# A change to a kernel

A Trainium2 kernel in raw Bass. Each change is traced through the code before it is run; then its result is given, and at the end why.

## The inputs

From the reference program:

~~~python
D_MODEL = 1024
BATCH = 1
SEQ = 256
DEPTH = 1
SSD_INNER = 2 * D_MODEL
SSD_HEAD_DIM = 64
SSD_HEADS = SSD_INNER // SSD_HEAD_DIM
SSD_GROUPS = 8
SSD_HEADS_PER_GROUP = SSD_HEADS // SSD_GROUPS
SSD_STATE = 128
SSD_CONV = 4
SSD_CHUNK = 128
SSD_CONV_DIM = SSD_INNER + 2 * SSD_GROUPS * SSD_STATE
SC_WIDTH = D_MODEL
SC_KERNEL = 3
N_EXPERTS = 64
TOP_K = 8
N_EXPERT_GROUPS = 8
TOPK_EXPERT_GROUPS = 4
D_EXPERT = 256
ROUTED_SCALE = 2.5
MOE_BLOCK = 128
LN_EPS = 1e-5
RMS_EPS = 1e-5
ALPHA = (2.0 * DEPTH) ** 0.25
BETA = (8.0 * DEPTH) ** -0.25
_IN_SIZES = (SSD_INNER, SSD_CONV_DIM, SSD_HEADS, SC_WIDTH, SC_WIDTH, SC_WIDTH, D_MODEL, D_MODEL)
IN_COLS = int(sum(_IN_SIZES))
IN_SPLITS = [int(v) for v in np.cumsum(_IN_SIZES)[:-1]]
DEPTH_2 = 2
HEAD_DIM = 64
FOX_HEADS = 8
FOX_WIDTH = FOX_HEADS * HEAD_DIM
POOL_GROUPS = 4
POOL_WINDOWS = (2, 4, 8, 16)
POOL_WIDTH = D_MODEL - FOX_WIDTH
POOL_GROUP_DIM = POOL_WIDTH // POOL_GROUPS
Q_BLOCK = 128
DECAY_LORA = 64
def setup_inputs(seed=0):
    out = dict(first_inputs(seed))
    for name, value in second_inputs(seed + 1).items():
        if name != "x":
            out[name + "_2"] = value
    return out
def setup_inputs(seed=0):
    import zlib
    import numpy as np
    out = dict(_drawn_inputs(seed))
    spreads = {}
    factors = {'ssd_conv_b': 8.0,
     'ssd_D': 7.569,
     'ssd_norm_w': 2.861,
     'hy_q_gain_2': 4.024,
     'hy_k_gain_2': 4.089,
     'rw_k_k_2': 6.462,
     'rw_ln_b_2': 6.932}
    for name, (base, spread) in spreads.items():
        noise = np.random.default_rng([zlib.crc32(name.encode()), seed]).standard_normal(out[name].shape)
        drawn = base * np.exp(spread * noise) if base else spread * noise
        out[name] = __import__('jax').numpy.asarray(drawn.astype(out[name].dtype))
    for name, factor in factors.items():
        out[name] = (out[name] * factor).astype(out[name].dtype)
    return out
~~~

## The kernel

This version passes the check below. Parts that the changes do not touch are left out, as marked.

~~~python
from contextlib import ExitStack
import numpy as np
import concourse.bass as bass
from concourse import mybir
from concourse.alu_op_type import AluOpType as ALU
ACT = mybir.ActivationFunctionType
F32 = mybir.dt.float32
F32R = mybir.dt.float32r
BF16 = mybir.dt.bfloat16
I32 = mybir.dt.int32
AX = mybir.AxisListType.X
P = 128
T = 256
D = 1024
# ... lines 15 to 31 left out
        self.flag, self.limit, self.after, self.items, self.adds = flag, limit, after, [], 0
# ... lines 33 to 54 left out
    def branch(self, flag, limit, after=()):
# ... lines 56 to 86 left out
    def act(self, after, out, in_, func=ACT.Copy, **kw):
# ... lines 88 to 90 left out
    def ts(self, after, out, a, s1, op0, s2=None, op1=ALU.bypass, **kw):
# ... lines 92 to 113 left out
def flat(x):
# ... lines 115 to 117 left out
    for y in x or ():
        yield from flat(y)
# ... lines 120 to 128 left out
class Core:
    def __init__(self, nc, ctx, ins):
# ... lines 131 to 139 left out
        self.banks = [Bank(ctx.enter_context(nc.psum_tensor(f"ps{i}", [P, 512], F32))) for i in range(8)]
# ... lines 141 to 151 left out
    def load(self, out, in_, after=(), queue=None):
# ... lines 153 to 184 left out
class Stream:
# ... lines 186 to 196 left out
        self.before = [()] * len(at)
# ... lines 198 to 243 left out
        _, place, part, group = s.key
# ... lines 245 to 260 left out
    def split(self, s, engine=None):
        core, last = self.core, s.hi_prev
        engine = engine or self.lo_engines[s.index % len(self.lo_engines)]
        s.lo = self.lo[s.place]
        a = core.act.act([s.landed, last.done if last else []], s.hi[:, 0:s.n], s.raw[:, 0:s.n])
# ... lines 266 to 295 left out
KINDS = dict(f=iter(FIXED_PAIRS), s=iter(SOLOS), p=iter(PAIRS), q=iter(QUADS))
# ... lines 297 to 330 left out
def plan():
# ... lines 332 to 334 left out
    def pair(key, mat, m0, nk=8, split=True):
        add(key, [(mat, P * k, m0 + P * m) for k in range(nk) for m in range(2)], split)
# ... lines 337 to 361 left out
    for i in range(8):
        add(("ssd_out", i), [("w_ssd_out", P * k, P * m) for k in range(8 * (i % 2), 8 * (i % 2) + 8) for m in (i - i % 2, i - i % 2 + 1)])
# ... lines 364 to 450 left out
def layer(S, keys, x, evac, banks, nk=8, steps=2, half=None):
    K = S.core
    hi, lo, ready = x
    mts = {}
    mine = {}
    for key in keys:
        tiles = list(enumerate(S.find(key).tiles))
        n = len(tiles) // 2
        mine[key] = tiles if half is None else tiles[n * half:n * (half + 1)]
        for _, (mat, _, m0) in mine[key]:
            mts.setdefault((mat, m0), len(mts))
    for key in keys:
        s = S.find(key) if half else S.take(key)
        nt = len(mine[key])
        for n, (t, (mat, k0, m0)) in enumerate(mine[key]):
            mt, k = mts[mat, m0], k0 // P
            pairno, odd = divmod(mt, 2)
            first, last = k == 0 and odd == 0, k == nk - 1
            if first:
                bank = banks[K.turn % len(banks)]
                K.turn += 1
            after = [s.ready if n == 0 else [], bank.free if first else [], ready[k]]
            o = bank[:, T * odd:T * (odd + 1)]
            w = slice(TILE * t, TILE * (t + 1))
            if s.split:
                tok = K.pe.mm(after, (o, s.hi[:, w], hi[:, k, :], first, False), (o, s.hi[:, w], lo[:, k, :], False, False),
                              (o, s.lo[:, w], hi[:, k, :], False, last))
            else:
                tok = K.pe.mm(after, (o, s.raw[:, w], hi[:, k, :], first, last))
            if n == nt - 1:
                s.done.append(tok)
            if last and (odd == 1 or mt == len(mts) - 1):
                bank.free = evac(pairno, bank, tok)
            if S.late and n == nt // 4:
                S.look(s, S.lead)
            if (n + 1) % max(1, nt // steps) == 0:
                yield
def weave(main, side, per, jobs=()):
    jobs = iter(jobs)
    for _ in main:
        for _ in range(per):
            next(side, None)
        for job in jobs:
            job()
            break
    return side
def chained(*gens):
    for gen in gens:
        yield from gen
def drain(*gens):
    for gen in gens:
        for _ in gen:
            pass
def halves(ap):
    return ap.rearrange("p (i t) -> p i t", i=2)
def split_x(K, xh, xl, k, x32, after, eng=None):
# ... lines 507 to 509 left out
class InverseRoot:
    def __init__(self, K, bank, eps):
        self.K, self.bank, self.eps = K, bank, eps
# ... lines 513 to 515 left out
    def add(self, ready, tile, first, last):
        b = self.bank
        self.done = self.K.pe.mm([ready, b.free if first else []], *[
            (b[:, i:i + 1], tile[:, P * i:P * (i + 1)], self.K.c["mean"][:, 0:1], first and i == 0, last) for i in range(2)])
# ... lines 520 to 524 left out
        K, b = self.K, self.bank
# ... lines 526 to 529 left out
        K, b = self.K, self.bank
        t = K.pe.mm([t, b.free], *[(b[:, P * i:P * (i + 1)], self.cols[:, i:i + 1].to_broadcast([P, P]), K.c["ident"][:, :], i == 0, True) for i in range(2)])
        return b[:, 0:T], t
def layer_norm(K, src, ready, sq, bm, bv, sq_free, out, dst=None, mean=None, gain=None):
# ... lines 534 to 549 left out
        _, gmean, bg, tile, spare = gain
# ... lines 551 to 567 left out
def modulation(K, S, i, share=False):
    s = S.take(("ada", i))
    sums = []
    for h in range(2):
        j = s.tiles[8 * h][1] // P
        w, a = s.raw[:, D * h:D * (h + 1)], K.acc[:, j:j + 1]
        if share and h:
            t = K.pool.tt([s.ready, K.t_csil, K.prod_free], K.prod[:, :], w, K.csil[:, :], ALU.mult)
            s.done.append(t)
            t = K.act.act([t], K.prod[:, :], K.prod[:, :], accum_out=a)
            K.prod_free = [t]
        else:
            t = K.dve.do([s.ready, K.t_csil, K.ada_last],
                         lambda e, w=w, a=a: e.tensor_tensor_reduce(K.scr[:, :], w, K.csil[:, :], 1.0, 0.0, ALU.mult, ALU.add, a))
            K.ada_last = [t]
            s.done.append(t)
        sums.append((j, a, t))
        yield
    for j, a, t in sums:
        plus = 1.0 if j // 8 in (1, 4) else 0.0
        K.mod_ready[j] = K.dve.stt([t, K.t_par], K.mod[:, j:j + 1], a, plus, K.par[:, C_BADA + j:C_BADA + j + 1], ALU.add, ALU.add)
def first_block(K, S):
# ... lines 590 to 599 left out
    K.csil = csil = K.buf("csil", A + 64, [P, D])
# ... lines 601 to 611 left out
    K.scr = K.buf("scr", A + 115, [P, D], BF16)
    yb = ch = K.buf("yb", A + 100, [P, 8, T])
    gate = K.buf("gate", A + 108, [P, 2, 2, T])
    xf = K.buf("xf", A + 16, [P, 8, T])
    sq = K.buf("sq", A + 24, [P, 8, T])
    K.prod = K.buf("prod", A + 96, [P, D])
    K.prod_free = []
    t_x = K.load(xf[:, :, :], K.ins["xT"].rearrange("p (j t) -> p j t", t=T))
    setup(K)
    par, t_par, ident = K.par, K.t_par, K.c["ident"]
    K.t_csil = K.load(csil[:, :], K.ins["c"].to_broadcast([P, D]))
    S.issue(1)
    t_mask = K.load(mask[:, :], K.cst("mask"), queue=act)
    K.t_csil = act.act([K.t_csil], csil[:, :], csil[:, :], ACT.Silu)
    t = dve.tt([t_x], sq[:, 0:4, :], xf[:, 0:4, :], xf[:, 4:8, :], ALU.add)
    t = dve.tt([t], sq[:, 4:6, :], sq[:, 0:2, :], sq[:, 2:4, :], ALU.add)
    t = t_sum = pe.mm([t, K.t_cst], *[(B[0][:, 0:T], K.c["mean"][:, :], sq[:, 4 + i, :], i == 0, i == 1) for i in range(2)])
    made = [dve.tt([t], xf[:, j, :], xf[:, j, :], B[0][:, 0:T], ALU.subtract) for j in range(8)]
    mods = [modulation(K, S, j, True) for j in range(8)]
    S.lead = 1
    root = InverseRoot(K, B[7], 0)
    root.squares(xf, made, sq, [t_sum])
    next(mods[0])
    t = root.columns()
    next(mods[0])
    r, t = root.row(t)
    rs = K.buf("rs", A + 92, [P, T])
    drain(mods[0])
    t_r = B[7].free = [dve.copy([t], rs[:, :], r)]
    h_ready = []
    for j in range(8):
        x = xf[:, j, :]
        t = dve.tt([t_r], x, x, rs[:, :], ALU.mult)
        t = dve.ts([t, K.mod_ready[8 + j], K.mod_ready[j]], x, x, K.mod[:, 8 + j:9 + j], ALU.mult, K.mod[:, j:j + 1], ALU.add)
        a = dve.copy([t], h_hi[:, j, :], x)
        h_ready.append([a, dve.tt([a], h_lo[:, j, :], x, h_hi[:, j, :].bitcast(F32), ALU.subtract)])
        s = S.take(("sc_ch", j))
        if j < 7:
            drain(mods[j + 1])
        else:
            S.lead, S.late = HIS, 1
            S.ahead(S.find(("B", 0)).index + 1)
        tiles = [(B[m // 2][:, T * (m % 2):T * (m % 2 + 1)], slice(TILE * m, TILE * (m + 1))) for m in range(16)]
        for m, (o, w) in enumerate(tiles):
            first = j == 0 and m % 2 == 0
            pe.mm([s.ready[0], h_ready[j], made if m == 0 else t_r if m == 14 else []],
                  (o, s.hi[:, w], h_hi[:, j, :], first, False), (o, s.hi[:, w], h_lo[:, j, :], False, False))
        done = [pe.mm([s.ready], (o, s.lo[:, w], h_hi[:, j, :], False, j == 7)) for o, w in tiles]
        s.done.append(done[15])
    h = (h_hi, h_lo, h_ready)
    for i in range(4):
        B[i].free = [act.act([done[2 * i + 1], K.prod_free], ch[:, 2 * i:2 * i + 2, :], halves(B[i][:, :]))]
    ch_made = []
    for i in range(4):
        o, b = ch[:, 2 * i:2 * i + 2, :], B[4 + i]
        b.free = [dve.tt([done[9 + 2 * i], B[i].free], o, halves(b[:, :]), o, ALU.mult)]
        ch_made.append(b.free)
    t_dt = []
    dt_raw = []
    def evac_dt(_, bank, done):
        t = act.act([done, t_par], dt[:, :], bank[0:32, 0:T], ACT.Identity, bias=par[0:32, C_DTB:C_DTB + 1])
        dt_raw.append(t)
        return [t]
    def steps_dt():
        d = dt[:, :]
        u, p, z, z2 = (tmp[0:32, i, :] for i in range(4))
        t = dve.stt([dt_raw], u, d, -1.0, d, ALU.mult, ALU.min)
        t = act.act([t], u, u, ACT.Exp)
        ta = act.act([t_par], K.small[0:32, 0:1], par[0:32, C_ALOG:C_ALOG + 1], ACT.Exp)
        yield
        t = dve.ts([t], z, u, 2.0, ALU.add)
        t = dve.recip([t], z, z)
        t = dve.tt([t], z, z, u, ALU.mult)
        t = dve.tt([t], z2, z, z, ALU.mult)
        yield
        t = dve.ts([t], p, z2, 2.0 / 17, ALU.mult)
        for c in (15, 13, 11, 9, 7, 5, 3):
            t = dve.stt([t], p, p, 2.0 / c, z2, ALU.add, ALU.mult)
        yield
        t = dve.stt([t], p, p, 2.0, z, ALU.add, ALU.mult)
        t = dve.stt([t], d, d, 0.0, p, ALU.max, ALU.add)
        t1 = dve.ts([t, ta], dA[:, :], d, K.small[0:32, 0:1], ALU.mult, -1.0, ALU.mult)
# ... lines 694 to 699 stand in the diff
                   *[(b[:, 64 + 32 * i:96 + 32 * i], Acs[:, P * i:P * (i + 1)]) for i in range(2)])
        t4 = dve.copy([tt], dtT[:, :, :], b[:, 0:64].rearrange("p (i h) -> p i h", i=2))
        t5 = dve.copy([tt], AcsT[:, :, :], b[:, 64:128].rearrange("p (i h) -> p i h", i=2))
        b.free = [t4, t5]
        t_dt.append([t3, t4, t5])
        yield
    dense = [B[0], B[1], B[2]]
    drain(layer(S, ["dt"], h, evac_dt, dense, steps=1))
    late = []
    def silu_late():
        for made, o, t in late:
            made.append(act.act([t], o, o, ACT.Silu))
        late.clear()
    def conv(dst, tile0, made):
        def evac(pairno, bank, done):
            t, js = [], (2 * pairno, 2 * pairno + 1)
            src = [bank[:, T * i:T * (i + 1)] for i in range(2)]
            for i, j in enumerate(js):
                f = tile0 + j
                t.append(act.act([done, t_par], dst[:, j, :], src[i], ACT.Identity, bias=par[:, C_CONVB + f:C_CONVB + f + 1],
                                 scale=par[:, C_CONVW + 96 + f:C_CONVW + 97 + f]))
            silu_late()
            for n in range(1, 4):
                for i, j in enumerate(js):
                    k = C_CONVW + 32 * (3 - n) + tile0 + j
                    o = dst[:, j, n:T]
                    t[i] = dve.stt([t] if n == 1 else [t[i]], o, src[i][:, 0:T - n], par[:, k:k + 1], o, ALU.mult, ALU.add)
            late.extend((made, dst[:, j, :], t[i]) for i, j in enumerate(js))
            return t
        return evac
    B_made, C_made, xs_made = [], [], []
    side = weave(layer(S, [("B", i) for i in range(4)], h, conv(Bm, 16, B_made), dense, steps=1), steps_dt(), 1)
    weave(layer(S, [("C", i) for i in range(4)], h, conv(Cm, 24, C_made), dense, steps=1), side, 1)
    drain(side)
    drain(layer(S, [("xs", i) for i in range(8)], h, conv(xs, 0, xs_made), dense))
    silu_late()
    y_made = [None] * 16
    def ssd():
        bT, bC, bR, bY = B[3], B[4], [B[5], B[6]], B[7]
        xT_made, xT_free, CB_made, CB_free = {}, {}, {}, {}
        E_free, sc_free = {}, {}
        def group(g):
            q = g % 2
            tt = pe.tr([bT.free, xs_made[2 * g], xs_made[2 * g + 1], K.t_cst], ident,
                       *[(bT[:, T * i + P * f:T * i + P * (f + 1)], xs[:, 2 * g + f, P * i:P * (i + 1)])
                         for i in range(2) for f in range(2)])
            tc = pe.mm([bC.free, B_made[g], C_made[g]],
                       (bC[:, 0:T], Bm[:, g, 0:P], Cm[:, g, :], True, True),
                       (bC[:, T:384], Bm[:, g, P:T], Cm[:, g, P:T], False, True))
            t = dve.tt([tt, t_dt, xT_free.get(g - 2)], xT[:, q, :, :].rearrange("p i (h d) -> p i h d", h=4),
                       bT[:, :].rearrange("p (i h d) -> p i h d", i=2, h=4),
                       dtT[:, :, 4 * g:4 * g + 4].unsqueeze(3).to_broadcast([P, 2, 4, 64]), ALU.mult)
            bT.free = [t]
            xT_made[g] = [t, tt]
            t = dve.tt([tc, t_mask, CB_free.get(g - 2)], CBm[:, q, :], bC[:, 0:384], mask[:, :], ALU.mult)
            bC.free = [t]
            CB_made[g] = [t]
        def decay(n):
            r, h0, bank = n % 2, 2 * n, bR[n % 2]
            tr = pe.mm([bank.free, t_dt], *[(bank[:, T * j:T * (j + 1)], ident[0:32, h0 + j:h0 + j + 1].to_broadcast([32, P]),
                                             Acs[:, :], j == 0, True) for j in range(2)])
            te = []
            for j in range(2):
                te.append(act.act([tr, E_free.get(n - 2)], E[:, r, j, 0:T], bank[:, T * j:T * (j + 1)], ACT.Relu, scale=-1.0,
                                  bias=AcsT[:, 0, h0 + j:h0 + j + 1]))
                te.append(act.act([tr, E_free.get(n - 2)], E[:, r, j, T:384], bank[:, T * j + P:T * (j + 1)], ACT.Relu,
                                  scale=-1.0, bias=AcsT[:, 1, h0 + j:h0 + j + 1]))
            bank.free = te
            E_made[n] = act.act([te], E[:, r, :, :], E[:, r, :, :], ACT.Exp, scale=-1.0)
        def score(n):
            r, g = n % 2, n // 2
            t = dve.tt([E_made[n], CB_made[g], sc_free.get(n - 2)], sc[:, r, :, :], E[:, r, :, :],
                       CBm[:, g % 2, :].unsqueeze(1).to_broadcast([P, 2, 384]), ALU.mult)
            E_free[n] = [t]
            CB_free.setdefault(g, []).append(t)
            sc_made[n] = [t]
        def output(n):
            r, g, i = n % 2, n // 2, n % 2
            calls = []
            for st in range(2):
                for j in range(2):
                    o = bY[64 * j:64 * (j + 1), 0:T] if st == 0 else bY[64 * j:64 * (j + 1), P:T]
                    w_ = xT[:, g % 2, st, P * i + 64 * j:P * i + 64 * (j + 1)]
                    calls.append((o, w_, sc[:, r, j, 0:T] if st == 0 else sc[:, r, j, T:384], st == 0, st == 1))
            ty = pe.mm([bY.free, sc_made[n], xT_made[g]], *calls)
            sc_free[n] = [ty]
            xT_free.setdefault(g, []).append(ty)
            t = dve.stt([ty, xT_made[g]], xs[:, n, :], xs[:, n, :], par[:, C_D + n:C_D + n + 1], bY[:, 0:T], ALU.mult, ALU.add)
            bY.free = [t]
            y_made[n] = t
        E_made, sc_made = {}, {}
        group(0)
        yield
        decay(0)
        yield
        for n in range(16):
            if n + 1 < 16:
                decay(n + 1)
            score(n)
            yield
            if n:
                output(n - 1)
                yield
            if n % 2 == 0 and n + 2 < 16:
                group(n // 2 + 1)
                yield
        output(15)
        yield
    side = ssd()
    u_ready, u_made = [], []
    st = dict(tmp_free=[t_dt])
    def conv3(f):
        if f < 8:
            o, i = tmp[:, f % 2, :], f // 2
            a = dve.ts([ch_made[i], st["tmp_free"]], o, ch[:, f, :], par[:, C_SCW + 16 + f:C_SCW + 17 + f], ALU.mult)
            for k in (1, 2):
                w = C_SCW + 8 * (2 - k) + f
                a = dve.stt([a], o[:, k:T], ch[:, f, 0:T - k], par[:, w:w + 1], o[:, k:T], ALU.mult, ALU.add)
            u_made.append(a)
    def evac_b(i):
        def evac(_, bank, done):
            a = dve.tt([done, u_made, st["tmp_free"]], tmp[:, 2:4, :], halves(bank[:, :]), tmp[:, 0:2, :], ALU.mult)
            for n in range(2):
                u_ready.append(split_x(K, s_hi, s_lo, 2 * i + n, tmp[:, 2 + n, :], [a], pool))
# ... lines 824 to 836 stand in the diff
    for i in range(4):
        weave(layer(S, [("sc_b", i)], h, evac_b(i), dense, steps=4), side, 1, jobs(8 + i))
        conv3(2 * i + 2)
        conv3(2 * i + 3)
    yb_made = [None] * 8
    def evac_sc(i):
        def evac(_, bank, done):
            yb_made[2 * i] = yb_made[2 * i + 1] = t = act.act([done, u_made], yb[:, 2 * i:2 * i + 2, :], halves(bank[:, :]))
            return [t]
        return evac
    for i in range(4):
        weave(layer(S, [("sc_out", i)], (s_hi, s_lo, u_ready), evac_sc(i), dense, steps=4), side, 1, jobs(12 + i))
    ga = K.buf("ga", A + 48, [P, 8, T])
    ga_made = [None] * 8
    gate_free = [[], []]
    def evac_gb(i):
        def evac(_, bank, done):
            q = i % 2
            t = act.act([done, gate_free[q]], gate[:, q, :, :], halves(bank[:, :]), ACT.Tanh, scale=0.5)
            t2 = pool.ts([t], gate[:, q, :, :], gate[:, q, :, :], 0.5, ALU.mult, 0.5, ALU.add)
            o = yb[:, 2 * i:2 * i + 2, :]
            t2 = pool.tt([t2, yb_made[2 * i]], o, o, gate[:, q, :, :], ALU.mult)
            yb_made[2 * i] = yb_made[2 * i + 1] = t2
            gate_free[q] = [t2]
            return [t]
        return evac
    def evac_ga(i):
        def evac(_, bank, done):
            o = ga[:, 2 * i:2 * i + 2, :]
            t = act.act([done, yb_made], o, halves(bank[:, :]), ACT.Tanh, scale=0.5)
            t2 = pool.ts([t], o, o, 0.5, ALU.mult, 0.5, ALU.add)
            ga_made[2 * i] = ga_made[2 * i + 1] = t2
            return [t]
        return evac
    for i in range(4):
        weave(layer(S, [("gb", i)], h, evac_gb(i), dense, steps=4), side, 1, jobs(16 + i))
    for i in range(2):
        weave(layer(S, [("ga", i)], h, evac_ga(i), dense, steps=4), side, 1)
    drain(side, st["mod"])
    tz = K.buf("tz", A + 32, [P, 2, 2, T])
    sqz = K.buf("sqz", A + 36, [P, 2, 2, T])
    yn = K.buf("yn", A + 40, [P, 2, T])
    r8 = K.buf("r8", A + 42, [P, 8, 2])
    K.prod = K.buf("prod2", A + 44, [P, D])
    y_hi = K.buf("y_hi", A + 68, [P, 16, T], F32R)
    y_lo = K.buf("y_lo", A + 84, [P, 16, T], F32R)
    tz_free, sq_free, sq_made, g_made, r_made = [[y_made], [y_made]], [[y_made], [y_made]], {}, [], {}
    ms, rb = B[3], [B[4], B[5]]
    y_ready = []
    yn_free = [[y_made, K.prod_free], [y_made]]
    def evac_z(g):
        def evac(_, bank, done):
            q, y = g % 2, xs[:, 2 * g:2 * g + 2, :]
            t = act.act([done, tz_free[q]], tz[:, q, :, :], halves(bank[:, :]), ACT.Silu)
            t2 = dve.tt([t, y_made], y, y, tz[:, q, :, :], ALU.mult)
            tz_free[q] = [t2]
            g_made.append(t2)
            sq_made[g] = act.act([t2, sq_free[q]], sqz[:, q, :, :], y, ACT.Square)
            return [t]
        return evac
    def mean_square(g):
        q = g % 2
        sq_free[q] = st["ms"] = pe.mm([sq_made[g], ms.free if g == 0 else []],
                                      *[(ms[:, 2 * g + i:2 * g + i + 1], sqz[:, q, f, P * i:P * (i + 1)], K.c["mean"][:, 0:1], g + i + f == 0, True)
                                        for i in range(2) for f in range(2)])
    def roots(g0, g1):
        o = r8[:, g0:g1, :]
        t = act.act([st["ms"], y_made], o, ms[:, 2 * g0:2 * g1].rearrange("p (g i) -> p g i", i=2), ACT.Sqrt, scale=4.0, bias=par[:, C_EPS:C_EPS + 1])
        if g1 == 8:
            ms.free = [t]
        t = dve.recip([t], o, o)
        for g in range(g0, g1):
            r_made[g] = t
    def norm_y(groups):
        for g in groups:
            if g % 2 == 0:
                b = rb[g // 2 % 2]
                t_b = pe.mm([r_made[g], b.free], *[(b[:, T * j + P * i:T * j + P * (i + 1)], r8[:, g + j, i:i + 1].to_broadcast([P, P]), ident[:, :],
                                                   i + j == 0, True) for j in range(2) for i in range(2)])
                made = []
            for i in range(2):
                f = 2 * g + i
                t = dve.stt([t_b, g_made[g], yn_free[i]], yn[:, i, :], xs[:, f, :], par[:, C_NORM + f:C_NORM + f + 1],
                            b[:, T * (g % 2):T * (g % 2 + 1)], ALU.mult, ALU.mult)
                made.append(t)
                yn_free[i] = split_x(K, y_hi, y_lo, f, yn[:, i, :], [t], pool if i else dve)
                y_ready.append(yn_free[i])
            b.free = made
            yield
    side = iter(())
    for g in range(8):
        weave(layer(S, [("z", g)], h, evac_z(g), dense), side, 1)
        if g:
            mean_square(g - 1)
# ... lines 931 to 936 stand in the diff
            side = chained(side, norm_y(range(4, 8)))
        weave(layer(S, [("ga", i)], h, evac_ga(i), dense, steps=4), side, 1)
        if i == 2:
            mean_square(7)
    drain(side)
    m_hi = K.buf("m_hi", A, [P, 8, T], F32R)
    m_lo = K.buf("m_lo", A + 8, [P, 8, T], F32R)
    m_ready = []
    def evac_ssd(pairno):
        def evac(_, bank, done):
            out = []
            for i in range(2):
                j = 2 * pairno + i
                t = dve.tt([done, ga_made[j]], ga[:, j, :], bank[:, T * i:T * (i + 1)], ga[:, j, :], ALU.mult)
                out.append(t)
                t = dve.tt([t, yb_made[j]], ga[:, j, :], ga[:, j, :], yb[:, j, :], ALU.add)
                m_ready.append(split_x(K, m_hi, m_lo, j, ga[:, j, :], [t], pool))
            return out
        return evac
    xa = K.buf("xa", A + 16, [P, 8, T])
    v = K.buf("v", A + 24, [P, 8, T])
    sq1 = K.buf("sq1", A + 32, [P, 8, T])
    x1 = K.buf("x1", A + 40, [P, 8, T])
# ... lines 960 to 967 stand in the diff
        for i in range(2):
            j = 2 * pairno + i
            v_ready.append(dve.stt([done, t_xa, K.mod_ready[16 + j]], v[:, j, :], bank[:, T * i:T * (i + 1)],
                                   K.mod[:, 16 + j:17 + j], xa[:, j, :], ALU.mult, ALU.add))
        return v_ready[-2:]
    gmean = K.buf("gmean", A + 61, [P, 2, T])
    t = pe.mm([B[6].free], (B[6][:, 0:16], K.c["mean"][:, :], par[:, C_LN1G:C_LN1G + 16], True, True))
    t_gb = dve.do([t], lambda e: e.tensor_reduce(K.small[:, 16:18], B[6][:, 0:16].rearrange("p (n j) -> p n j", n=2), AX, ALU.add))
    B[6].free = [t_gb]
    for i in range(4):
        drain(layer(S, [("w_o", i)], (m_hi, m_lo, m_ready), lambda _, b, d, i=i: evac_o(i, b, d), dense))
    for i in range(RING, RING + 4):
        S.before[i] = m_ready
    S.late = 0
    x1_ready = []
    def out_x1(j, t):
        x1_ready.append(act.act([t], x1[:, j, :], v[:, j, :], ACT.Identity, bias=par[:, C_LN1B + j:C_LN1B + j + 1],
                                scale=par[:, C_LN1G + j:C_LN1G + j + 1]))
    t = layer_norm(K, v, v_ready, sq1, B[3], B[4], [], out_x1, gain=(C_LN1G, (K.small[:, 16:17], t_gb), B[5], gmean[:, 0, :], gmean[:, 1, :]))
    return x1, x1_ready, (K.small[:, 17:18], gmean[:, 0, :], [t, t_gb])
def moe(K, S, x1, x1_ready, x1_mean, norm):
    pe, act, dve = K.pe, K.act, K.dve
    B, A, R = K.banks, AREA, AREA + 56
    par, ident = K.par, K.c["ident"]
    iota = K.c["iota"]
    h2 = K.buf("h2", A, [P, 8, T])
    h2_hi = K.buf("h2_hi", A + 8, [P, 8, T], F32R)
    h2_lo = K.buf("h2_lo", A + 48, [P, 8, T], F32R)
    v2 = K.buf("v2", A + 24, [P, 8, T])
    sq2 = K.buf("sq2", A + 32, [P, 8, T])
    n_hi = K.buf("n_hi", A + 16, [P, 2, D], F32R)
    n_lo = K.buf("n_lo", A + 32, [P, 2, D], F32R)
    hs = K.buf("hs", A + 100, [P, 2, T])
    hs_hi = K.buf("hs_hi", A + 102, [P, 2, T], F32R)
    hs_lo = K.buf("hs_lo", A + 104, [P, 2, T], F32R)
    h2_ready, h2_split = [], []
    def out_h2(j, t):
        t = act.act([t, K.mod_ready[32 + j], K.mod_ready[24 + j]], h2[:, j, :], v2[:, j, :], ACT.Identity,
                    scale=K.mod[:, 32 + j:33 + j], bias=K.mod[:, 24 + j:25 + j])
        h2_ready.append(t)
        h2_split.append(split_x(K, h2_hi, h2_lo, j, h2[:, j, :], [t]))
    layer_norm(K, x1, x1_ready, sq2, B[3], B[4], [], out_h2, dst=v2, mean=x1_mean)
    s = S.take("router")
    b = B[7]
    for k in range(8):
        w = s.raw[:, P * (k // 2) + 64 * (k % 2):P * (k // 2) + 64 * (k % 2) + 64]
        t = pe.mm([s.ready, h2_ready[k], b.free if k == 0 else []],
                  *[(b[:, 64 * i:64 * (i + 1)], h2[:, k, P * i:P * (i + 1)], w, k == 0 and i == 0, k == 7) for i in range(2)])
    s.done.append(t)
    sig = K.buf("sig", R, [P, 2, 64])
    bi = K.buf("bi", R + 0.5, [P, 2, 64])
    bm = K.buf("bm", R + 1, [P, 2, 64])
    mr = K.buf("mr", R + 1.5, [P, 2, 64])
    g8 = K.buf("g8", R + 2, [P, 16, 8])
    gt = K.buf("gt", R + 2.5, [P, 16, 8])
    eq = K.buf("eq", R + 3, [P, 16, 8])
    gs = K.buf("gs", R + 3.5, [P, 16])
    cnt = K.buf("cnt", R + 3.5625, [P, 16])
    mx = K.buf("mx", R + 3.625, [P, 2, 8])
    gsum = K.buf("gsum", R + 3.6875, [P, 2])
    M = K.buf("M", R + 4, [P, 2, 64], BF16)
    tri = K.buf("tri", R + 4.25, [P, P], BF16)
    ones = K.buf("ones", R + 4.5, [P, P], BF16)
    one_of = K.buf("one_of", R + 4.75, [64, 64], BF16)
    G = K.buf("G", R + 5, [P, 2, 64])
    Gs = K.buf("Gs", R + 5.5, [P, 2, 2, 64], F32R)
    rm = K.buf("rm", R + 6.5, [P, 2, 64])
    rmT = K.buf("rmT", R + 7, [64, T], BF16)
    flags = K.buf("flags", R + 7.5, [1, len(GROUPS)], I32)
    gc = K.buf("gc", R + 7.625, [P, 2])
    junk = K.buf("junk", R + 7.6875, [P, 8])
    order = K.buf("order", R + 7.75, [1, N_EXPERTS], I32)
    rmU = K.buf("rmU", R + 1.5, [P, 2, 64])
    kb = K.buf("kb", R + 2, [64, 64])
    tie = K.buf("tie", R + 2.25, [64, 64])
    Pi = K.buf("Pi", R + 2.5, [64, 64])
    Pib = K.buf("Pib", R + 2.75, [64, 64], BF16)
    rmTu = K.buf("rmTu", R + 3, [64, T], BF16)
    kc = K.buf("kc", R + 3.75, [64, 2])
    cb = K.buf("cb", R + 3.875, [64, 2], BF16)
# ... lines 1048 to 1075 left out
    st = {}
# ... lines 1077 to 1084 left out
    drain(layer(S, ["sh_gate"], (h2_hi, h2_lo, h2_split), evac_gate, two))
    drain(layer(S, ["sh_up"], (h2_hi, h2_lo, h2_split), evac_up, two))
# ... lines 1087 to 1117 left out
    S.order, S.order_ready = order, [t1]
# ... lines 1119 to 1147 left out
    for n, (_, k0, m0) in enumerate(s.tiles):
# ... lines 1149 to 1163 left out
    y_hi = K.buf("ye_hi", A + 24, [P, 2, D], F32R)
    y_lo = K.buf("ye_lo", A, [P, 2, D], F32R)
# ... lines 1166 to 1226 left out
    def down(q, ws):
        out, w = [], P // len(ws)
        for n in range(2):
# ... lines 1230 to 1233 left out
            a = act.act([t, free[f"y{q}"]], y_hi[:, q, o], b[:, :])
            a = dve.tt([a], y_lo[:, q, o], b[:, :], y_hi[:, q, o].bitcast(F32), ALU.subtract)
# ... lines 1236 to 1241 left out
    def combine(q, z):
        calls = []
        for m in range(8):
            o = acc[m // 2][:, T * (m % 2):T * (m % 2 + 1)]
            for y in (y_hi, y_lo):
# ... lines 1247 to 1270 left out
        before = dict(free), [list(flat(b.free)) for b in B]
# ... lines 1272 to 1294 left out
    for j in range(8):
        v_ready.append(dve.stt([made["acc"], t_x1, K.mod_ready[40 + j]], v3[:, j, :], acc[j // 2][:, T * (j % 2):T * (j % 2 + 1)],
                               K.mod[:, 40 + j:41 + j], x1[:, j, :], ALU.mult, ALU.add))
# ... lines 1298 to 1303 left out
    after = [made["acc"]] + [s.done for s in S.user[RING:]]
# ... lines 1305 to 1307 left out
def layer_across(S, keys, x, evac, banks):
    K = S.core
# ... lines 1310 to 1312 left out
    for n, key in enumerate(keys):
        s = S.take(key)
        for q in range(4):
            k = 4 * n + q
            w = slice(512 * q, 512 * (q + 1))
            first, last = k == 0, k == 4 * len(keys) - 1
            for i in range(2):
                b, t = mine[i], slice(P * i, P * (i + 1))
                after = [s.ready, ready[k], b.free if first else []]
                if s.split:
                    tok = K.pe.mm(after, (b[:, :], hi[:, k, t], s.hi[:, w], first, False), (b[:, :], lo[:, k, t], s.hi[:, w], False, False),
                                  (b[:, :], hi[:, k, t], s.lo[:, w], False, last))
                else:
                    tok = K.pe.mm(after, (b[:, :], hi[:, k, t], s.raw[:, w], first, last))
                if q == 3 and i == 1:
                    s.done.append(tok)
                if last:
# ... lines 1330 to 1332 left out
    def __init__(self, K, total, sq, r=None, gain=None, hi=None, lo=None):
        self.K, self.total, self.sq, self.r, self.gain, self.hi, self.lo = K, total, sq, r, gain, hi, lo
        self.ready = [None] * 8
        self.done = []
    def pair(self, n, x, ready, after=(), eng=None):
        K = self.K
# ... lines 1339 to 1382 left out
def fox(K, S, x2, x2_ready, after, norm, out):
# ... lines 1384 to 1386 left out
    dense = B[0:5]
# ... lines 1388 to 1413 left out
    st = {}
# ... lines 1415 to 1417 left out
    def later(evac):
# ... lines 1419 to 1439 left out
        for _ in range(4):
# ... lines 1441 to 1464 left out
    drain(layer(S, [("q", 0)], h, later(evac_qk(0)), dense), layer(S, ["hy_f"], h, later(evac_f), dense, steps=1))
# ... lines 1466 to 1468 left out
    side = weave(layer(S, [("q", 1)], h, lambda n, b, d: evac(1, b, d), dense), side, 1)
    side = weave(layer(S, [("k", 0), ("k", 1)], h, evac_qk(1), dense), side, 1)
# ... lines 1471 to 1494 left out
    def attention():
        spans = ((0, P, 0), (P, 384, 1))
        p_made = {}
        def scores(j):
# ... lines 1499 to 1503 left out
            more = [[(B[3 + e][:, a:z], ident[0:8, 2 * j + e:2 * j + e + 1].to_broadcast([8, P]), nc[:, 0:z - a], False, True)
                     for a, z, i in spans] for e in range(2)]
            inter = [x for ab in zip(*calls) for x in ab]
            t = pe.mm([q_made[j], q_made[4 + j], st["c"], B[3].free, B[4].free], *inter, *more[0], *more[1])
# ... lines 1508 to 1564 left out
    weave(layer_across(S, [("v", 0), ("v", 1)], h, evac_v, dense), norm_qk, 1)
    drain(norm_qk)
    pl_ready = []
    def pooled():
        for g in range(4):
            b = dense[K.turn % 3]
# ... lines 1571 to 1578 left out
    def mixed():
        s = S.take("pool")
        for g in range(4):
            b = dense[K.turn % 3]
# ... lines 1583 to 1594 left out
    def project(n):
        s = S.take(("hy_out", n))
        for t, (_, k0, m0) in enumerate(s.tiles):
# ... lines 1598 to 1601 left out
            first, last = n == 0 and t % 2 == 0 and m % 2 == 0, n == 3 and t % 2 == 1
            tok = pe.mm([s.ready if t == 0 else [], b.free if first else [], cat_ready[k]],
                        (o, wh, cat_hi[:, k, :], first, False), (o, wh, cat_lo[:, k, :], False, False), (o, wl, cat_hi[:, k, :], False, last))
            if last and m % 2:
# ... lines 1606 to 1614 left out
    S.lo_engines = (pool,)
    side = attention()
    next(side)
    dense = B[0:3]
    fill = chained(layer(S, [("og", 0)], h, evac_og, dense, steps=4), layer_across(S, [("u", 0), ("u", 1)], h, evac_u, dense), pooled(),
                   layer(S, [("og", 1)], h, lambda _, b, d: evac_og(1, b, d), dense, steps=4), mixed(), project(0), project(1))
    for n, _ in enumerate(fill):
        if n % 3 == 2:
            next(side, None)
    drain(side)
    drain(project(2), project(3))
    S.lo_engines = (dve,)
# ... lines 1627 to 1632 left out
def ffn(K, S, n, x, x_ready, norm, out, after=()):
    pe, act, dve, pool = K.pe, K.act, K.dve, K.pool
    B, A = K.banks, AREA
    dense = B[0:4]
# ... lines 1637 to 1644 left out
    st = {}
    waiting = []
    K.turn += (3 - K.turn) % 4
    late, last = [], []
    def rest():
        for m, t in last:
            free[m % 2] = split_x(K, m_hi, m_lo, m, mid[:, m % 2, :], [t, after], pool)
            m_ready.append(free[m % 2])
        last.clear()
        for m, t in late:
            q = m % 2
            a = act.act([t], sg[:, q, 0, :], sg[:, q, 0, :], ACT.Silu)
            last.append((m, dve.tt([a, free[q]], mid[:, q, :], sg[:, q, 1, :], sg[:, q, 0, :], ALU.mult)))
            sg_free[q] = [last[-1][1]]
# ... lines 1659 to 1664 left out
    def later(m):
# ... lines 1666 to 1672 left out
    for m in range(22):
        drain(layer(S, [("gate_up", n, m)], h, later(m), dense))
# ... lines 1675 to 1688 left out
    drain(layer(S, [("down", n, i) for i in range(11)], (m_hi, m_lo, m_ready), evac_down, dense, nk=22))
# ... lines 1690 to 1693 left out
def rwkv(K, S, x, x_ready, norm, out):
# ... lines 1695 to 1697 left out
    dense = B[0:4]
# ... lines 1699 to 1730 left out
    (rr, t_r), _ = norm.finish(B[7], [norm.total[:, 0, :], norm.total[:, 1, :], norm.sq[:, 0, :], norm.sq[:, 1, :]])
# ... lines 1732 to 1741 left out
    def mix(c, after=()):
# ... lines 1743 to 1747 left out
    def halve(c, after=()):
# ... lines 1749 to 1763 left out
    drain(mix("a"), mix("k"))
    st = {}
    S.lead = 1
    def last():
# ... lines 1768 to 1782 left out
    drain(layer(S, ["wa1"], product("w"), evac_lora(0, ACT.Tanh), dense, steps=1, half=0))
    drain(layer(S, ["wa1"], product("a"), evac_lora(1, ACT.Copy), dense, steps=1, half=1))
    t_low1 = last()
    drain(layer(S, ["wa2"], (lora, None, [low_made[0]]), evac_sig(lambda j: quads(sig[:, j, :]), C_W0, sig_made), dense, nk=1, steps=1, half=0))
    drain(layer(S, ["wa2"], (lora[:, 1:2, :], None, [low_made[1]]), evac_sig(lambda j: both(bk, j, 1, 1), C_A0, a_made), dense, nk=1, steps=1, half=1))
    t_low2 = last()
# ... lines 1789 to 1793 left out
    drain(mix("r"))
# ... lines 1795 to 1801 left out
    drain(halve("r", t_low1), mix("v"))
# ... lines 1803 to 1855 left out
    drain(layer(S, [("rw_k", 0)], product("k"), evac_k(0), dense))
    for n in range(3):
        part = layer(S, [("rw_k", n + 1)], product("k"), evac_k(n + 1), dense, steps=8)
        side = prepare(n)
        for i, _ in enumerate(part):
# ... lines 1861 to 1864 left out
    t_k = last()
# ... lines 1866 to 1969 left out
        for i, _ in enumerate(main):
# ... lines 1971 to 2124 left out
    part = layer(S, [("rw_r", 0)], product("r"), evac_r(0), B[0:4], steps=8)
    side = prepare(3)
    for i, _ in enumerate(part):
# ... lines 2128 to 2131 left out
    beside(layer(S, [("rw_r", 1)], product("r"), evac_r(1), B[0:4], steps=8), (inverse, 0, 1), (mixing, 0, 1))
    for n in range(2, 4):
        beside(layer(S, [("rw_r", n)], product("r"), evac_r(n), B[0:4], steps=8), (inverse, 0, 0.5))
# ... lines 2135 to 2137 left out
    drain(bonus_steps)
    t_bonus = st["bonus"]
    centered = center()
    more = chained(products(0, rho, pool), turned(0, t_TT))
    levels = lower()
    beside(layer_across(S, [("rw_v1", 0), ("rw_v1", 1)], product("v"), evac_v(1), B[0:4]), (inverse, 0, 4), (more, 0, 1), (centered, 6, 1), (levels, 6, 1))
    t_v = last()
# ... lines 2145 to 2147 left out
    beside(layer(S, ["g1"], product("g"), evac_gl, B[7:8], steps=8), (levels, 0, 1), (centered, 0, 1), (more, 1, 1), (first, 3, 1))
    t_g1 = last()
    ring.append(B[7])
    t_SB = pool.fill([st["rk"], rho, t_g1], SB[:, :, :], 0.0)
    drain(levels, centered, more)
# ... lines 2153 to 2231 left out
    rows, after = vr(3), [[], []]
# ... lines 2233 to 2242 left out
    for _ in zip(normed(1, 0), normed(1, 1)):
        pass
    for half in range(2):
        drain(back[0][half], back[1][half])
# ... lines 2247 to 2253 left out
    S.lead = HIS
    drain(layer(S, [("rw_o", i) for i in range(4)], (o_hi, o_lo, o_ready), evac_out, B[0:4]))
# ... lines 2256 to 2294 left out
    for _, tiles, _ in slots:
# ... lines 2296 to 2342 left out
def setup(K):
    con = constants()
    K.c = {}
    K.ccol = {}
    at = 0
    for n in CONST:
        K.ccol[n] = (at, con[n].shape[1])
        at += con[n].shape[1]
    K.cst = lambda n: K.ins["cst"][:, K.ccol[n][0]:K.ccol[n][0] + K.ccol[n][1]]
    n = NPAR + sum(con[n].shape[1] for n in STAY)
    K.par = K.buf("par", 0, [P, n + sum(LATE_COLS.values())])
    K.t_par = K.load(K.par[:, 0:n], K.ins["par"][:, 0:n])
    K.t_cst = [K.t_par]
    at = NPAR
    for n in STAY:
        K.c[n] = K.par[:, at:at + con[n].shape[1]]
        at += con[n].shape[1]
    for n in LATE:
        K.c[n] = K.par[:, at:at + LATE_COLS[n]]
        at += LATE_COLS[n]
    assert at * 4 <= 8 * 1024
    K.acc = K.buf("acc", 9, [P, 48])
    K.mod = K.buf("mod", 9.25, [P, 48])
    K.small = K.buf("small", 9.5, [P, 64])
    K.mod_ready = [None] * 48
    K.nroot = 0
    K.ada_last = []
def setup_late(K):
    n = NPAR + sum(K.c[m].shape[1] for m in STAY)
    K.t_late = K.load(K.par[:, n:], K.ins["par"][:, n:], queue=K.act)
def program(nc, ins, out):
    with ExitStack() as ctx:
        K = Core(nc, ctx, ins)
        S = Stream(K, plan(), ins["wts"], ins["experts"])
        x, ready, after, norm = moe(K, S, *first_block(K, S), fox_norm(K))
# ... lines 2378 to 2380 left out
        x, ready, after = rwkv(K, S, x, ready, mix, second.pair)
# ... lines 2382 to 2386 left out
def kernel(**inputs):
    import concourse.bacc as _bacc
    from concourse.bass_utils import run_bass_kernel_spmd as _run
# ... lines 2390 to 2399 left out
~~~

## The check

Each version is built for the chip and then run in the instruction-level simulator with its race detector on. The run must end, and the outputs must be finite and agree with the reference within bounds. A version can fail by a data race, a semaphore race, a deadlock, NaN or inf, wrong values, a read of memory that it has not written, or a refusal by the build. The simulator fills memory that was never written with NaN and refuses most reads of bytes that still belong to an earlier tile. The race detector takes semaphore waits and drains, with what follows from them, as order. Queue order serves between TensorE's matmuls and transposes, except in the row-tile case below; on another engine it does not order a compute instruction's write after an earlier compute instruction's read, whatever the distance. It also counts as data races, when nothing orders them, two engines on one PSUM bank and 32-partition quadrant, reads included; two matmuls from different row tiles of one tiling mode into one bank and quadrant; and two Pool instructions in which different Q7 cores both read or both write the same 16 partitions, the cores being counted from each operand's start partition. A wait on an engine's compute instruction covers its earlier compute instructions. Most reads of SBUF or PSUM bytes last written under another tensor's name are refused, padding included.

## Change 1, to the kernel above

~~~diff
--- before.py
+++ after.py
@@ -694,6 +694,8 @@
         t2 = dve.fill([t], z2, 0.0)
         t3 = dve.do([t1, t2], lambda e: e.tensor_tensor_scan(Acs[:, :], dA[:, :], z2, 0.0, ALU.add, ALU.add))
         yield
+        yield
+        yield
         b = B[7]
         tt = pe.tr([t3, K.t_cst, b.free], ident,
                    *[(b[:, 32 * i:32 * (i + 1)], d[:, P * i:P * (i + 1)]) for i in range(2)],
@@ -824,13 +826,14 @@
             st["tmp_free"] = u_ready[-2:]
             return [a]
         return evac
-    def jobs(n, *more):
+    def jobs(n, later=0):
         m = modulation(K, S, n, True)
         yield lambda: drain(st["mod"])
+        for _ in range(later):
+            yield lambda: None
         yield lambda: next(m)
         yield lambda: next(m)
         st["mod"] = m
-        yield from more
     st["mod"] = iter(())
     conv3(0)
     conv3(1)
@@ -931,6 +934,7 @@
         if g == 5:
             roots(0, 4)
             side = norm_y(range(4))
+    st["mod"] = iter(())
     for i in range(2, 4):
         if i == 3:
             roots(4, 8)
@@ -960,8 +964,8 @@
     setup_late(K)
     t_xa = K.load(xa[:, :, :], K.ins["xT"].rearrange("p (j t) -> p j t", t=T), after=[y_ready], queue=act)
     for i in range(4):
-        drain(layer(S, [("ssd_out", 2 * i), ("ssd_out", 2 * i + 1)], (y_hi, y_lo, y_ready), evac_ssd(i), dense, nk=16))
-        drain(modulation(K, S, 20 + i, True))
+        weave(layer(S, [("ssd_out", 2 * i), ("ssd_out", 2 * i + 1)], (y_hi, y_lo, y_ready), evac_ssd(i), dense, nk=16), (), 0, jobs(20 + i, 1))
+    drain(st["mod"])
     t_xa = act.act([t_xa], xa[:, :, :], xa[:, :, :], ACT.Copy, scale=ALPHA)
     v_ready = []
     def evac_o(pairno, bank, done):
~~~

### Trace

1. Hunks in order.
 - `steps_dt` gains two bare `yield`s before `b = B[7]`; this moves B[7], `dtT` and `AcsT` work later.
 - `jobs(n, later=0)` replaces `*more`, adding `later` empty jobs between the drain of `st["mod"]` and the two `next(m)`.
 - `st["mod"] = iter(())` is set before the `ga` loop over 2, 3.
 - The ssd_out loop replaces `drain(layer)` plus `drain(modulation(K, S, 20 + i, True))` with `weave(..., (), 0, jobs(20 + i, 1))`; `drain(st["mod"])` follows. It touches the ada slots, `K.prod`, `K.scr`, `K.acc`, `K.mod`, `K.mod_ready`.

2. Extra yields. Does `steps_dt` still finish before its readers? It now has seven yields: after Exp, z2, the series, scan, two bare, and the end. The B weave has four keys at steps=1, so four nexts; the C weave gives four more, and `drain(side)` closes the rest. `t_dt` is filled before `ssd()` starts and before `st = dict(tmp_free=[t_dt])`. B[7] is not in `dense` (B[0..2]), so nothing takes it between. The transposes still carry `t3` and `b.free`. Closed.

3. Old users of `jobs`. With later=0 there are three jobs: drain, next, next. `layer` on one 16-tile key with steps=4 yields at n=3, 7, 11, 15, so four trips. On trip four, `for job in jobs` resumes the generator past its third yield, runs `st["mod"] = m`, and ends. The next trip's first job drains m. For 16..19 the last m is drained by `drain(side, st["mod"])`. These users are unaffected, and the reset to `iter(())` replaces an exhausted generator.

4. Stream order at ssd_out. Is ada 20+i taken before ssd_out 2i+1, against the old take order? Each ssd_out key has 8 × 2 = 16 tiles; steps=2 gives yields at n=7 and n=15. Two keys give four yields. Trip 1 runs the drain, trip 2 the empty job with key 2i finished, trip 3 the first `next(m)` when key 2i+1 has already been taken. The order 2i, 2i+1, ada stays. That is what the empty job buys.

5. `weave` with side `()` and per 0: `range(0)` never calls `next(side, None)`, so the tuple is harmless.

6. Does m reach its end? Jobs are now four: drain, None, next, next. Trips are four. Trip 4 executes the second `next(m)` and hits `break`, leaving `jobs` suspended at its fourth yield. `main` then ends. `st["mod"] = m` stands after that yield and needs a fifth resume that never comes; the suspended generator is dropped when `weave` returns. This holds for i = 0, 1, 2 and 3 alike.

7. What is lost. `modulation` yields once per h; two nexts run the h=0 and h=1 products into `K.acc` and append `s.done`, so the ring slots still free. The closing loop `K.mod_ready[j] = K.dve.stt(... K.mod[:, j:j + 1] ...)` stands after the second yield and needs a third next. The first job of the next trip drains `iter(())`, as does the new `drain(st["mod"])`. So no such stt is traced for ada 20..23.

8. Which columns? Ada 0..7 serve `mod_ready[0..15]` by the uses at `8 + j` and `j`, two per ada, so 20..23 serve 40..47. The add of tiles for ada is left out, but 24 keys over 48 columns agree. `K.mod` is a [P, 48] buffer at 9.25, and only this stt is printed as writing it.

9. The reader. `moe` ends with `dve.stt([made["acc"], t_x1, K.mod_ready[40 + j]], v3[:, j, :], ..., K.mod[:, 40 + j:41 + j], ...)`. `mod_ready[40 + j]` is still `None`; `flat` uses `x or ()`, so no build error and no wait. The pointer scalar reads 128 × 4 bytes per j that nothing wrote. No writer exists, so there is no race and no semaphore left unmet.

10. Remaining: `K.prod` ("prod2", A+44) shares bytes with `x1` (A+40..48), but `x1` is written by `out_x1` after w_o, behind the stream, as before; the h=1 product still takes `K.prod_free`. The PE work itself is unchanged in banks and waits.

11. Forecast: the certain fault, on every schedule, is the read of `K.mod` columns 40..47 never written. It would show either as an unwritten read or as the NaN fill; the read itself comes first.

Verdict before the run: it reads memory that it has not written, or goes out of bounds (chance of passing: 4 in 100).

### Result

The version read memory that it had not written, or went out of bounds.

~~~text
RuntimeError: Attempt to read data for sbuf tensor mod_102 (id: 60) accessed memory that's uninitialized
~~~

## Trying a fix

Steps 6 to 9 found this fault. The message's `mod` is `K.mod`: its columns 40..47 stay unwritten, because `weave` drops `jobs` suspended at the fourth yield, before `st["mod"] = m`. A repair must store `m` before that last yield.

~~~diff
--- before.py
+++ after.py
@@ -833,6 +833,6 @@
             yield lambda: None
         yield lambda: next(m)
+        st["mod"] = m
         yield lambda: next(m)
-        st["mod"] = m
     st["mod"] = iter(())
     conv3(0)
~~~

The fourth trip now stores `m` before its job runs, so the next layer's first job, or the closing `drain(st["mod"])`, traces the two missing `stt`. The earlier users with three jobs drain the same generators on the same trips. Take order does not change. The remaining risk is a fault hidden in left-out stream code, since the ada take now precedes the end of `ssd_out` 2i+1; that seems small. Chance of passing: 88 in 100.

The patched version passed the check.

The run confirms that the stored `m` is drained and the refused read is gone; the patched version was not run on a chip. The patch cures the fault and keeps the weaving and the two bare yields, which no run tested alone. The try's "columns 40..47" is a guess at the left-out ada tiles: the printed lines give eight columns among 16..47. Its "must store `m` before that last yield" is too strict: what the code needs is that each `m` gets its third resume before its columns are read, and a fifth resume of `jobs` after each layer would also let the hand-over run.

## Why change 1 failed

The deciding rule comes from the code: a Python generator runs the statement after a `yield` only when it is resumed again, and `weave` resumes `jobs` once per trip of `main`.

Which eight columns stay unwritten depends on the ada tiles, which are left out. They lie in 16..47, since ada 0..7 serve 0..15. All of 16..47 are read later, by `evac_o`, `out_h2` and the `stt` at the end of `moe`, and a `None` entry in `K.mod_ready` gives no wait on a writer. If they are the last eight, that `stt` makes the refused read; the message does not name the reader.

Before the change, `drain(modulation(K, S, 20 + i, True))` ran the closing `stt` outright. A chip would be harmed: the code never computes those values, so whatever bytes stood in those columns would be used in their place.

The trace in hindsight. Step 6 decided it, and its recount agrees: yields at n=7 and n=15 of each key. Step 3's contrast also holds, since three jobs in four trips leave one resume for the assignment. Step 2's seven yields against four and four nexts recount correctly. Step 7 finds the missing `stt`, and step 9 names a reader that fits the message if step 8's columns are right.

Step 8's 40..47 is not settled by its count: `h_ready` needs `K.mod_ready[j]` and `K.mod_ready[8 + j]` when only ada 0..j are drained, so keys need not hold neighbouring columns. The message confirms the buffer but not the columns. Steps 9 and 11 and the cause of the try lean on them.

Step 10's "behind the stream, as before" names no chain, but most of one is printed: the last `act` on `K.prod` is issued before `t_xa = act.act(...)` on the same engine, the `stt` in `evac_o` waits on `t_xa`, and `out_x1` reads the `v` it writes. The waits inside `layer_norm` are left out; the patched version's pass shows no race there in the simulator.

To carry over. When work moves into a generator stepped by another loop, count the resumes against the yields and check whether any statement after the last yield, here the hand-over `st["mod"] = m`, still gets its resume.
